# A change to a kernel

A Trainium2 kernel in Tile. Each change is traced through the code before it is run; then its result is given, and at the end why.

## The inputs

From the reference program:

~~~python
D_MODEL = 1024
BATCH = 1
SEQ = 256
DEPTH = 4
GRID_W = 64
CTX_LEN = 256
N_MIXERS = 4
D_FF = 4 * D_MODEL
ALPHA = (2 * DEPTH) ** 0.25
BETA = (8 * DEPTH) ** -0.25
NORM_EPS = 1e-6
ROPE_BASE = 10000.0
QUERY_BLOCK = 128
CHUNK = 64
MLA_HEADS = D_MODEL // 64
MLA_NOPE = 64
MLA_ROPE = 32
MLA_V = 64
MLA_KV_LORA = 4 * MLA_V
MLA_Q_LORA = 3 * MLA_KV_LORA
DIFF_HEAD_DIM = 64
DIFF_HEADS = D_MODEL // (2 * DIFF_HEAD_DIM)
DIFF_WIDTH = DIFF_HEADS * 2 * DIFF_HEAD_DIM
GLA_HEADS = 4
GLA_KEY_DIM = D_MODEL // 2
GLA_VALUE_DIM = D_MODEL
GLA_DK = GLA_KEY_DIM // GLA_HEADS
GLA_DV = GLA_VALUE_DIM // GLA_HEADS
GLA_GATE_RANK = 16
GLA_GATE_NORM = 16.0
GLA_IN_WIDTH = 2 * GLA_KEY_DIM + 2 * GLA_VALUE_DIM + 2 * GLA_GATE_RANK
GDN_HEAD_DIM = 128
GDN_KEY_HEADS = D_MODEL // GDN_HEAD_DIM
GDN_VALUE_HEADS = 2 * GDN_KEY_HEADS
GDN_KEY_DIM = GDN_KEY_HEADS * GDN_HEAD_DIM
GDN_VALUE_DIM = GDN_VALUE_HEADS * GDN_HEAD_DIM
GDN_CONV = 5
N_A = (DEPTH + 3) // 4
N_B = (DEPTH + 2) // 4
~~~

The reference program's inputs, by name, type and shape:

~~~text
x: float32 [1, 256, 1024]
c: float32 [1, 1024]
ctx: float32 [1, 256, 1024]
c_ctx: float32 [1024]
ada_w: float32 [4, 1024, 6144]
ada_b: float32 [4, 6144]
ln1_g: float32 [4, 1024]
ln1_b: float32 [4, 1024]
ln2_g: float32 [4, 1024]
ln2_b: float32 [4, 1024]
mlp_w1: float32 [4, 1024, 4096]
mlp_w2: float32 [4, 4096, 1024]
mla_w_in: float32 [1, 1024, 1056]
mla_q_norm: float32 [1, 768]
mla_kv_norm: float32 [1, 256]
mla_w_qb: float32 [1, 768, 1536]
mla_w_kvb: float32 [1, 256, 2048]
mla_w_out: float32 [1, 1024, 1024]
diff_w_in: float32 [1, 1024, 3072]
diff_lambda_q1: float32 [1, 64]
diff_lambda_k1: float32 [1, 64]
diff_lambda_q2: float32 [1, 64]
diff_lambda_k2: float32 [1, 64]
diff_subln: float32 [1, 128]
diff_w_out: float32 [1, 1024, 1024]
gla_w_in: float32 [1, 1024, 3104]
gla_gate_w_fwd: float32 [1, 16, 512]
gla_gate_b_fwd: float32 [1, 512]
gla_gate_w_bwd: float32 [1, 16, 512]
gla_gate_b_bwd: float32 [1, 512]
gla_norm: float32 [1, 256]
gla_w_out: float32 [1, 1024, 1024]
gdn_w_in: float32 [1, 1024, 6208]
gdn_conv_w: float32 [1, 5, 4096]
gdn_a_log_fwd: float32 [1, 16]
gdn_dt_bias_fwd: float32 [1, 16]
gdn_a_log_bwd: float32 [1, 16]
gdn_dt_bias_bwd: float32 [1, 16]
gdn_norm: float32 [1, 128]
gdn_w_out: float32 [1, 2048, 1024]
~~~

## The kernel

This version passes the check below. Parts that the changes do not touch are left out, as marked.

~~~python
import math
from contextlib import ExitStack
import numpy as np
import concourse.bass as bass
import concourse.tile as tile
from concourse import mybir
from concourse._compat import with_exitstack
F32 = mybir.dt.float32
F32R = mybir.dt.float32r
U32 = mybir.dt.uint32
AF = mybir.ActivationFunctionType
ALU = mybir.AluOpType
AX = mybir.AxisListType
PSUM = bass.MemoryType.PSUM
D = 1024
S = 256
T2 = 512
DEPTH = 4
FF = 4096
ALPHA = (2 * DEPTH) ** 0.25
EPS = 1e-6
KT = D // 128
LAT = (0, S)
CTX = (S, T2)
class Cols:
    def __init__(self):
        self.at, self.n = {}, 0
    def add(self, name, n):
# ... lines 29 to 31 left out
for _n, _w in [("c", 8), ("c_ctx", 8), ("ada_b", 192), ("ln1_g", 32), ("ln1_b", 32), ("ln2_g", 32), ("ln2_b", 32),
               ("mla_q_norm", 6), ("mla_kv_norm", 2), ("diff_subln", 1), ("gla_norm", 2), ("gdn_norm", 1), ("gdn_conv", 160)]:
    COLS.add(_n, _w)
def _cols(v):
    return np.asarray(v).reshape(-1, 128).T
def _wa(w, kc=8):
    k, f = w.shape
    w = w.reshape(k // (128 * kc), kc, 128, f // 128, 128)
    return np.ascontiguousarray(w.transpose(3, 0, 2, 1, 4)).reshape(f // 128, k // (128 * kc), 128, kc * 128)
def _wb(w):
    k, f = w.shape
    w = w.reshape(k // 256, 2, 128, f // 512, 512)
    return np.ascontiguousarray(w.transpose(3, 0, 2, 1, 4)).reshape(f // 512, k // 256, 128, 1024)
def _rope(dim):
    n_freq = dim // 4
    f = np.float32(10000.0) ** (-np.arange(n_freq, dtype=np.float32) / np.float32(n_freq))
    tok = np.arange(S)
    ang = np.concatenate([np.outer(f, (tok // 64).astype(np.float32)), np.outer(f, (tok % 64).astype(np.float32))], 0)
    p = np.arange(128)
    ang = ang[(p % dim) // 2].astype(np.float32)
    sign = np.where(p % 2 == 0, -1.0, 1.0).astype(np.float32)[:, None]
    return [np.cos(ang), np.sin(ang) * sign]
def _layout(x):
    g = {k: np.asarray(v) for k, v in x.items()}
    g["gdn_conv"] = g["gdn_conv_w"][0]
    o = {}
    o["hT"] = np.concatenate([g["x"][0].T.reshape(KT, 128, S), g["ctx"][0].T.reshape(KT, 128, S)], 2)
    o["cols"] = np.concatenate([_cols(g[n]) for n in COLS.at], 1)
    a = g["ada_w"].reshape(DEPTH, KT, 128, 3, 2048)
    o["ada"] = a.transpose(0, 3, 1, 2, 4)
    o["w1"] = np.stack([_wa(g["mlp_w1"][i]) for i in range(DEPTH)])
    o["w2"] = np.stack([_wa(g["mlp_w2"][i]) for i in range(DEPTH)])
    w = g["mla_w_in"][0]
    o["mla_in"] = _wa(np.concatenate([w[:, 768:1024]] + [w[:, 1024:1056]] * 4 + [w[:, :768]], 1))
    w = g["mla_w_qb"][0].reshape(768, 16, 96)
    o["mla_qb"] = _wa(np.concatenate([w[:, :, :64].reshape(768, 1024), w[:, :, 64:].reshape(768, 512)], 1), 6)
# ... lines 68 to 72 left out
    o["diff_qk"] = np.stack([_wa(w[:, :1024])[:, 0], _wa(w[:, 1024:2048])[:, 0]], 1)
    o["diff_v"] = _wb(w[:, 2048:])
    o["diff_out"] = _wa(g["diff_w_out"][0])
    o["lam"] = np.stack([g["diff_lambda_q1"][0], g["diff_lambda_q2"][0], g["diff_lambda_k1"][0], g["diff_lambda_k2"][0]])
    w = g["gla_w_in"][0]
    o["gla_qk"] = np.stack([_wa(w[:, :512])[:, 0], _wa(w[:, 512:1024])[:, 0]], 1)
# ... lines 79 to 81 left out
    wg = np.zeros((33, 2, 512), np.float32)
    for e, d in enumerate(("fwd", "bwd")):
# ... lines 84 to 88 left out
    o["gdn_q"], o["gdn_k"], o["gdn_v"], o["gdn_z"] = (
# ... lines 90 to 92 left out
    o["gdn_out"] = w.transpose(0, 3, 2, 1, 4).reshape(4, 4, 128, 1024)
    gp = np.stack([np.stack([g[f"gdn_{n}_{d}"][0] for d in ("fwd", "bwd")]) for n in ("a_log", "dt_bias")])
    o["gdn_gate"] = np.concatenate([np.repeat(gp[None], 64, 0), np.repeat(gp[None, :, ::-1], 64, 0)], 0)
    t, c = np.arange(128)[:, None], np.arange(128)[None]
# ... lines 97 to 102 stand in the diff
    same = t // 64 == c // 64
    o["tri"] = np.stack([(t <= c) & same, (t > c) & same, (t >= c) & same, (t < c) & same, t <= c, t >= c],
                        1).astype(np.float32)
    o["rope"] = np.concatenate(_rope(32) + _rope(64), 1)
    o["swap"] = np.eye(128, dtype=np.float32)[np.arange(128) ^ 1]
    o["ident"] = np.eye(128, dtype=np.float32)
    return {k: np.ascontiguousarray(v) for k, v in o.items()}
class Trunk:
    def __init__(self, ctx, tc, ins, out, layers=(0, 1, 2, 3), mixers=(0, 1, 2, 3), last=DEPTH - 1):
        self.ctx, self.tc, self.nc, self.I, self.out = ctx, tc, tc.nc, ins, out
        self.layers, self.mixers, self.last = layers, mixers, last
        nc = self.nc
        pool = lambda name, bufs, **k: ctx.enter_context(tc.tile_pool(name=name, bufs=bufs, **k))
        self.const = pool("const", 1)
        self.big = pool("big", 1)
        self.wraw = pool("wraw", 2)
        self.tmp = pool("tmp", 4)
        self.acc = pool("acc", 4, space=PSUM)
        self.st = pool("st", 2, space=PSUM)
        self.ax = pool("ax", 2, space=PSUM)
        nc.scalar.preload_act_table_set("natural_log_exp_and_others")
        c = self.const
        self.cols = c.tile([128, COLS.n], F32, name="cols")
        nc.sync.dma_start(self.cols, ins["cols"])
# ... lines 127 to 130 left out
        self.epsc = c.tile([128, 1], F32, name="epsc")
        nc.vector.memset(self.epsc, EPS)
        self.one = c.tile([128, 1], F32, name="one")
        nc.vector.memset(self.one, 1.0)
        self.z = self.big.tile([128, KT, T2], F32, name="z")
    def open_u(self, pool, t=T2):
        p = pool("u", 1)
        self.uh = p.tile([128, KT, t], F32R, name="uh")
        self.ul = p.tile([128, KT, t], F32R, name="ul")
    def col(self, name, i=0, n=None):
        a, w = COLS.at[name]
        n = w if n is None else n
        return self.cols[:, a + i:a + i + n]
    def weights(self, src, width=1024):
# ... lines 145 to 149 left out
        nc.scalar.copy(hi[:, :width], raw[:, :width])
# ... lines 151 to 155 left out
        mm(ps, lhsT=ah, rhs=bl, start=start, stop=False)
        mm(ps, lhsT=ah, rhs=bh, start=False, stop=False)
        mm(ps, lhsT=al, rhs=bh, start=False, stop=stop)
    def proj(self, blocks, n=T2, t0=0, kc=8, x=None, outer=False):
        xh, xl = x or (self.uh, self.ul)
        sl = slice(t0, t0 + n)
        if outer:
# ... lines 163 to 168 left out
            yield from pss
            return
        for b in blocks:
# ... lines 172 to 176 left out
            yield ps
    def silu_small(self, out, x, w):
        nc = self.nc
        e = self.tmp.tile([128, w], F32, name="se")
        nc.scalar.activation(e, x, AF.Exp, scale=-1.0)
# ... lines 182 to 184 left out
    def ada_prepare(self):
# ... lines 186 to 188 left out
        self.sT = self.first.tile([128, KT, 32], F32, name="sT")
        nc.vector.memset(self.sT, 0.0)
        self.silu_small(self.sT[:, :, 0], self.col("c"), KT)
        self.silu_small(self.sT[:, :, 1], self.col("c_ctx"), KT)
    def ada(self, i):
        nc = self.nc
        mods = self.const.tile([128, 48, 2], F32, name=f"mods{i % 2}")
        for grp in range(3):
            ps = self.ax.tile([128, 512], F32, name="ax")
            for k in range(KT):
                ws = []
                for half in range(2):
                    w = self.adap.tile([128, 1024], F32, name="adaw")
                    nc.sync.dma_start(w, self.I["ada"][i, grp, k, :, 1024 * half:1024 * half + 1024])
                    ws.append(w)
                for b in range(4):
                    nc.tensor.matmul(ps[32 * b:32 * b + 32, :], lhsT=self.sT[:, k, :],
                                     rhs=ws[b // 2][:, 512 * (b % 2):512 * (b % 2) + 512], start=k == 0, stop=k == KT - 1)
            y = self.tmp.tile([128, 512], F32, name="t512")
            nc.scalar.copy(y, ps)
            tr = self.ax.tile([128, 512], F32, name="ax")
# ... lines 210 to 212 left out
            for r in range(2):
                nc.vector.tensor_tensor(mods[:, 16 * grp:16 * grp + 16, r].rearrange("p (g s) -> p g s", g=4),
                                        v[:, :, :, r],
                                        self.col("ada_b", 48 * i + 16 * grp, 16).rearrange("p (g s) -> p g s", g=4),
                                        op=ALU.add)
        self.mods = getattr(self, "mods", {})
        self.mods[i] = mods
    def coef(self, i, sub, r):
# ... lines 221 to 224 left out
        a = self.const.tile([128, 8], F32, name=f"cA{sub}{r}")
        b = self.const.tile([128, 8], F32, name=f"cB{sub}{r}")
# ... lines 227 to 229 left out
        else:
            gn, bn, j = ("ln1_g", "ln1_b", i) if sub else ("ln2_g", "ln2_b", i - 1)
            g, be = self.col(gn, 8 * j, 8), self.col(bn, 8 * j, 8)
            nc.vector.scalar_tensor_tensor(a, sc, 1.0, g, op0=ALU.add, op1=ALU.mult)
            nc.vector.scalar_tensor_tensor(b, sc, 1.0, be, op0=ALU.add, op1=ALU.mult)
# ... lines 235 to 237 left out
    def alpha(self, i, sub):
        nc = self.nc
        gn, bn, j = ("ln1_g", "ln1_b", i) if sub else ("ln2_g", "ln2_b", i - 1)
        g = self.const.tile([128, 8], F32, name=f"aG{sub}")
        b = self.const.tile([128, 8], F32, name=f"aB{sub}")
        nc.vector.tensor_scalar_mul(g, self.col(gn, 8 * j, 8), -0.5 * ALPHA)
        nc.vector.tensor_scalar_mul(b, self.col(bn, 8 * j, 8), ALPHA)
        return g, b
    def ln_add(self, d, t):
# ... lines 247 to 254 left out
        if d == 3:
            cp = self.st.tile([128, T2], F32, name="st")
# ... lines 257 to 261 left out
        for e in range(0 if d == 3 else d, d + 1):
            nc.vector.tensor_sub(z[:, e, :t], z[:, e, :t], self.cs[:, :t])
            sq = self.s2 if e == 0 else self.tmp.tile([128, T2], F32, name="t512")
            nc.scalar.square(sq[:, :t], z[:, e, :t])
# ... lines 266 to 268 left out
            nc.vector.tensor_add(self.s2[:, :t], self.s2[:, :t], sq[:, :t])
    def ln_finish(self, t):
        nc = self.nc
        m = self.st.tile([128, T2], F32, name="st")
        nc.tensor.matmul(m[:, :t], lhsT=self.ones, rhs=self.s1[:, :t], start=True, stop=True)
        q = self.st.tile([128, T2], F32, name="st")
        nc.tensor.matmul(q[:, :t], lhsT=self.ones, rhs=self.s2[:, :t], start=True, stop=True)
        mean = self.big.tile([128, T2], F32, name="mean")
        nc.scalar.mul(mean[:, :t], m[:, :t], 1.0 / D)
        v = self.tmp.tile([128, T2], F32, name="t512")
        nc.vector.tensor_mul(v[:, :t], mean[:, :t], mean[:, :t])
        nc.vector.scalar_tensor_tensor(v[:, :t], q[:, :t], 1.0 / D, v[:, :t], op0=ALU.mult, op1=ALU.subtract)
        rstd = self.big.tile([128, T2], F32, name="rstd")
        self.rsqrt(rstd[:, :t], v[:, :t])
        return mean, rstd
    def rsqrt(self, out, x):
        nc = self.nc
        nc.scalar.activation(out, x, AF.Ln, bias=self.epsc)
        nc.scalar.activation(out, out, AF.Exp, scale=-0.5)
        w = self.tmp.tile([128, T2], F32, name="t512")[:, :out.shape[1]]
        nc.scalar.square(w, out)
        nc.vector.scalar_tensor_tensor(w, x, EPS, w, op0=ALU.add, op1=ALU.mult)
        nc.vector.scalar_tensor_tensor(out, w, 3.0, out, op0=ALU.subtract, op1=ALU.mult)
    def normed(self, d, t, mean, rstd):
        nc = self.nc
        n = self.tmp.tile([128, T2], F32, name="t512")
        nc.vector.tensor_sub(n[:, :t], self.z[:, d, :t], mean[:, :t])
        nc.vector.tensor_mul(n[:, :t], n[:, :t], rstd[:, :t])
        return n
    def enter(self, i, sub, t, stats):
        nc = self.nc
        streams = [LAT, CTX][:1 if t == S else 2]
        co = [self.coef(i, sub, r) for r in range(len(streams))]
# ... lines 302 to 304 left out
        for d in range(KT):
            if first:
                n = self.z[:, d, :]
            else:
                n = self.normed(d, t, *stats)
            u = self.tmp.tile([128, T2], F32, name="t512")
            for (a, b), (ca, cb, _) in zip(streams, co):
                nc.vector.tensor_scalar(u[:, a:b], n[:, a:b], ca[:, d:d + 1], cb[:, d:d + 1], op0=ALU.mult, op1=ALU.add)
            nc.scalar.copy(self.uh[:, d, :t], u[:, :t])
# ... lines 314 to 316 left out
            else:
                nc.scalar.activation(self.z[:, d, :t], n[:, :t], AF.Identity, scale=ag[:, d:d + 1], bias=ab[:, d:d + 1])
        self.gates = [g for _, _, g in co]
    def residual(self, d, ps, t):
        nc = self.nc
        for (a, b), g in zip([LAT, CTX][:1 if t == S else 2], self.gates):
            nc.vector.scalar_tensor_tensor(self.z[:, d, a:b], ps[:, a:b], g[:, d:d + 1], self.z[:, d, a:b],
                                           op0=ALU.mult, op1=ALU.add)
    def mlp(self, i, t):
        nc = self.nc
        with self.tc.tile_pool(name=f"hid{i}", bufs=1) as hp:
            for blk in range(4):
                hh = hp.tile([128, 8, T2], F32R, name="hh")
                hl = hp.tile([128, 8, T2], F32R, name="hl")
                for g in range(2):
                    blocks = [self.I["w1"][i, blk * 8 + g * 4 + j, 0] for j in range(4)]
                    for j, ps in enumerate(self.proj(blocks, n=t, outer=blk == 0 and g == 0)):
                        f = g * 4 + j
                        r = self.tmp.tile([128, T2], F32, name="t512")
                        nc.scalar.activation(r[:, :t], ps[:, :t], AF.Relu)
                        nc.vector.tensor_mul(r[:, :t], r[:, :t], r[:, :t])
                        nc.scalar.copy(hh[:, f, :t], r[:, :t])
                        nc.vector.tensor_sub(hl[:, f, :t], r[:, :t], hh[:, f, :t].bitcast(F32))
                for d in range(KT):
# ... lines 341 to 348 left out
    def split(self, hi, lo, x):
        self.nc.scalar.copy(hi, x)
        self.nc.vector.tensor_sub(lo, x, hi.bitcast(F32))
    def rsqrt_sum(self, out, s, n, t):
        nc = self.nc
        ps = self.st.tile([128, T2], F32, name="st")
        nc.tensor.matmul(ps[:, :t], lhsT=self.ones, rhs=s, start=True, stop=True)
        nc.scalar.mul(s, ps[:, :t], 1.0 / n)
        self.rsqrt(out, s)
    def rope(self, x, swapped, tab, out):
        nc = self.nc
        ps = self.ax.tile([128, T2], F32, name="ax")
# ... lines 361 to 365 left out
    def softmax(self, p, ps, n, scale):
# ... lines 367 to 369 left out
        nc.vector.tensor_scalar_mul(m[:, 1:2], m[:, 0:1], -scale)
        nc.scalar.activation(p[:, :n], ps[:, :n], AF.Exp, scale=scale, bias=m[:, 1:2], accum_out=m[:, 2:3])
        nc.vector.reciprocal(m[:, 3:4], m[:, 2:3])
        return m[:, 3:4]
    def out_proj(self, blocks, t, kc=8):
        for d, ps in enumerate(self.proj(blocks, n=t, kc=kc)):
            self.residual(d, ps, t)
            self.ln_add(d, t)
    def mixer0(self, i):
        nc, I = self.nc, self.I
        with ExitStack() as ctx:
            pool = lambda n, b, **k: ctx.enter_context(self.tc.tile_pool(name=n, bufs=b, **k))
            big, vp, gen = pool("mla", 1), pool("mlav", 2), pool("mlag", 12)
            self.sm = pool("mlas", 8)
            rows = lambda: gen.tile([128, T2], F32, name="row")
# ... lines 385 to 389 left out
            def latent(blocks, dst, gain, n):
                raw = []
                ss = rows()
                for j, ps in enumerate(self.proj(blocks)):
# ... lines 394 to 396 left out
                    sq = ss if j == 0 else self.tmp.tile([128, T2], F32, name="t512")
# ... lines 398 to 414 left out
            scale = 96 ** -0.5
# ... lines 416 to 435 left out
                    ol = self.st.tile([128, T2], F32, name="st")
                    oc = self.st.tile([128, T2], F32, name="st")
# ... lines 438 to 453 left out
                            tp = self.ax.tile([128, T2], F32, name="ax")
# ... lines 455 to 475 left out
        ps = [self.acc.tile([128, T2], F32, name="acc") for _ in range(4)]
# ... lines 477 to 486 left out
    def mixer1(self, i):
        nc, I = self.nc, self.I
        lam0 = 0.8 - 0.6 * math.exp(-0.3 * i)
        with ExitStack() as ctx:
            pool = lambda n, b, **k: ctx.enter_context(self.tc.tile_pool(name=n, bufs=b, **k))
            big, gen = pool("diff", 1), pool("diffg", 12)
            self.sm = pool("diffs", 8)
            rows = lambda: gen.tile([128, T2], F32, name="row")
# ... lines 495 to 514 left out
            scale = 64 ** -0.5
            def finish(h):
                sq, rs = rows(), rows()
# ... lines 518 to 552 left out
                        tp = self.ax.tile([128, T2], F32, name="ax")
# ... lines 554 to 558 left out
                    op = self.st.tile([128, T2], F32, name="st")
# ... lines 560 to 567 left out
    def mixer2(self, i):
        nc, I = self.nc, self.I
        with ExitStack() as ctx:
            pool = lambda n, b, **k: ctx.enter_context(self.tc.tile_pool(name=n, bufs=b, **k))
            big, vp, gen = pool("gla", 1), pool("glav", 2), pool("glag", 13)
            sm, sp = pool("glas", 4), pool("glast", 3)
            rows = lambda: gen.tile([128, T2], F32, name="row")
# ... lines 575 to 596 left out
            for h in range(4):
# ... lines 598 to 615 left out
                for e in range(2):
# ... lines 617 to 638 left out
                    sc = self.ax.tile([128, T2], F32, name="ax")
# ... lines 640 to 653 left out
                    sf, ss = first, second
# ... lines 655 to 662 left out
                    kt = self.ax.tile([128, T2], F32, name="ax")
# ... lines 664 to 667 left out
                    st, prev = {}, None
# ... lines 669 to 672 left out
                        up = self.st.tile([128, T2], F32, name="st")
# ... lines 674 to 686 left out
                for tt in (2, 3, 0, 1):
# ... lines 688 to 694 left out
                    sq = self.tmp.tile([128, T2], F32, name="t512")
                    nc.scalar.activation(sq[:, :256], op[:, :256], AF.Square, accum_out=ss4[:, tt:tt + 1])
                rs = sm.tile([128, 4], F32, name="rs")
# ... lines 698 to 702 left out
                for j in range(2):
                    tp = self.ax.tile([128, T2], F32, name="ax")
# ... lines 705 to 707 left out
                    nc.scalar.activation(o[:, 2 * h + j], tp, AF.Copy, scale=gain[:, j:j + 1])
            for f, ps in enumerate(self.proj([I["gla_g"][f] for f in range(8)])):
                sg = self.tmp.tile([128, T2], F32, name="t512")
# ... lines 711 to 714 left out
            self.out_proj([I["gla_out"][d, 0] for d in range(KT)], T2)
    STEPS = ((0, 0), (1, 0), (1, 1), (0, 1))
    def gdn_gates(self, big, rows):
        nc, I = self.nc, self.I
# ... lines 719 to 725 left out
        ps = self.acc.tile([128, T2], F32, name="acc")
# ... lines 727 to 730 left out
        self.stored(lambda o, x: nc.scalar.copy(o, x), ba[0:64], ps[0:64], 2)
        tp = self.ax.tile([128, T2], F32, name="ax")
# ... lines 733 to 743 left out
        bc = lambda n: gate[:, n:n + 1].to_broadcast([128, 4, 2, 16])
        nc.vector.tensor_tensor(x[1], x[1], bc(1), op=ALU.add)
        e, d, y = (big.tile([128, 128], F32, name=f"gt{j}") for j in range(3))
        nc.vector.tensor_scalar_min(d, a, 0.0)
        nc.vector.scalar_tensor_tensor(e, d, 2.0, a, op0=ALU.mult, op1=ALU.subtract)
# ... lines 749 to 753 left out
        nc.vector.tensor_scalar(y, e, 1.0 / 17, 1.0 / 15, op0=ALU.mult, op1=ALU.add)
# ... lines 755 to 757 left out
        nc.vector.scalar_tensor_tensor(y, y, 2.0, d, op0=ALU.mult, op1=ALU.mult)
        nc.vector.scalar_tensor_tensor(y, a, 0.0, y, op0=ALU.max, op1=ALU.add)
        nc.scalar.activation(gate[:, 0], gate[:, 0], AF.Exp)
        nc.vector.tensor_scalar_mul(gate[:, 0], gate[:, 0], -1.0)
        nc.vector.tensor_tensor(x[1], y.rearrange("p (t c h) -> p t c h", t=4, c=2), bc(0), op=ALU.mult)
# ... lines 763 to 776 left out
        for p in range(2):
            nc.vector.tensor_tensor(self.bd[:, p], self.bd[:, p], beta[:, :, p], op=ALU.mult)
# ... lines 779 to 781 left out
    def stored(f, out, x, streams):
        o = out[:, :S * streams].rearrange("p (s w a i) -> p a s w i", w=2, a=2, i=64)
        x = x[:, :S * streams].rearrange("p (s t) -> p s t", t=S)
        for a, v in enumerate((x[:, :, 0:128], x[:, :, 128:256][:, :, ::-1])):
            f(o[:, a], v.rearrange("p s (w i) -> p s w i", w=2))
    @staticmethod
    def tile_of(x, t):
        return x[:, 128 * t:128 * t + 128]
    def half_of(self, x, t, h):
        return x[:, 128 * t + 64 * h:128 * t + 64 * h + 64]
# ... lines 792 to 823 stand in the diff
            nc.vector.tensor_tensor(gm3, self.mask[:, p:p + 1].to_broadcast([128, 8, 64]),
                                    self.g[:, t, p, 8 * grp:8 * grp + 8].unsqueeze(2).to_broadcast([128, 8, 64]), op=ALU.mult)
            dp = self.acc.tile([128, T2], F32, name="acc")
            for h in range(8):
                for a in range(2):
                    r = slice(64 * a, 64 * a + 64)
# ... lines 830 to 842 stand in the diff
            yield
        lu = lm.rearrange("p t h c -> p (t h) c")
        four = lambda: self.x4.tile([128, 32, 32], F32, name="x4")
        xc, x, v = four(), four(), four()
        for q in range(4):
            b = 32 * (q % 2)
            nc.scalar.copy(xc[32 * q:32 * q + 32], lu[32 * q:32 * q + 32, :, b:b + 32])
        sw = lambda a: a.rearrange("p x y -> p y x")
        low = sw if p == 1 else (lambda a: a)
        nc.vector.transpose(out=low(x), in_=sw(xc))
# ... lines 853 to 859 stand in the diff
            w = tmp[:, :n * m].rearrange("p (i c) -> p i c", c=m)
            nc.vector.tensor_tensor(w, x[:, j + 1:, j:j + 1].to_broadcast([128, n, m]), v[:, j:j + 1, :m].to_broadcast([128, n, m]), op=ALU.mult)
            nc.vector.tensor_tensor(v[:, j + 1:, :m], v[:, j + 1:, :m], w, op=ALU.subtract)
            cost += 0.12 + 0.0021 * n * m
            if cost > 1.0:
                cost = 0.0
                yield
# ... lines 867 to 869 left out
        yield
# ... lines 871 to 873 left out
        for a in range(2):
            for b in range(2):
                nc.scalar.copy(uc[quad(a, b), :, 32 * b:32 * b + 32], un[quad(a, b)])
# ... lines 877 to 880 left out
        yield
        for u0 in (0, 16):
            yp = self.ax.tile([128, T2], F32, name="ax")
            zp = self.ax.tile([128, T2], F32, name="ax")
# ... lines 885 to 888 left out
            nc.scalar.copy(y[:, u0:u0 + 16].rearrange("p u c -> p (u c)"), yp)
            yield
# ... lines 891 to 893 left out
                    nc.tensor.matmul(zp[quad(a, k), 32 * u:32 * u + 32], lhsT=y[r, u0 + u], rhs=un[r, u0 + u], start=True, stop=True)
            for a in range(2):
                nc.scalar.mul(uc[quad(a, k), u0:u0 + 16, 32 * (1 - k):32 * (1 - k) + 32],
                              zp[quad(a, k)].rearrange("p (u c) -> p u c", c=32), -1.0)
# ... lines 898 to 911 stand in the diff
        for t in range(4):
            ps = self.acc.tile([128, T2], F32, name="acc")
            for j in range(4):
                k = self.kT[4 * grp + j]
# ... lines 916 to 919 left out
            nc.scalar.copy(self.kk[t].rearrange("p k c -> p (k c)"), ps[:, :256])
# ... lines 921 to 923 left out
            for j in range(4):
                for a in range(2):
                    nc.tensor.matmul(ps[64 * a:64 * a + 64, 64 * j:64 * j + 64], lhsT=self.half_of(self.kT[4 * grp + j], t, a),
                                     rhs=self.half_of(self.qT(4 * grp + j), t, a), start=True, stop=True)
            for p in range(2):
                self.kq[p, t] = self.kkp.tile([128, 4, 64], F32, name=f"kq{p}{t}")
                nc.vector.tensor_tensor(self.kq[p, t], ps[:, :256].rearrange("p (k c) -> p k c", k=4),
                                        self.mask[:, 2 + p:3 + p].to_broadcast([128, 4, 64]), op=ALU.mult)
    def qT(self, h):
        return self.z[:, h, S:]
    def gdn_value(self, h):
        nc, I = self.nc, self.I
        (ps,) = self.proj([I["gdn_v"][h]])
# ... lines 937 to 939 left out
        tp = self.ax.tile([128, T2], F32, name="ax")
# ... lines 941 to 943 left out
        nc.scalar.copy(v, tp)
        nc.sync.dma_start(self.spill[f"v{h // 4}"][:, :, h % 4], v.rearrange("p (t d) -> p t d", t=4))
    def gdn_gate(self, h):
        nc, I = self.nc, self.I
# ... lines 948 to 951 left out
    def gdn_chain(self, sub):
        nc = self.nc
        grp, ho = sub // 2, 4 * (sub % 2)
# ... lines 955 to 958 left out
        st = [self.stp.tile([128, 4, 128], F32, name="S") for _ in range(2)]
        row = [slice(64 * a, 64 * a + 64) for a in range(2)]
        hv = lambda j: slice(4 * sub + j, 4 * sub + j + 1)
        for stream in (1, 0):
# ... lines 963 to 965 left out
            for p in range(2):
                uc.append(self.ucp.tile([128, 2, 4, 64], F32, name="uc"))
                src = self.spill[f"uc{grp}{p}"].rearrange("p (t h) c -> p t h c", t=4)
                nc.sync.dma_start(uc[p], src[:, 2 * stream:2 * stream + 2, ho:ho + 4])
                if stream == 0:
                    at.append(self.atp.tile([128, 2, 4, 64], F32, name="at"))
                    nc.sync.dma_start(at[p], self.spill[f"at{grp}{p}"].rearrange("p t (h c) -> p t h c", h=8)[:, :, ho:ho + 4])
            kt = self.ktk.tile([128, 2, 2, 128], F32, name="kt")
            tp = self.ax.tile([128, T2], F32, name="ax")
            for j in range(2):
                for w in range(2):
                    nc.tensor.transpose(tp[:, 256 * w + 128 * j:256 * w + 128 * j + 128],
                                        self.tile_of(self.kT[2 * sub + j], 2 * stream + w), self.ident)
            nc.scalar.copy(kt.rearrange("p w j d -> p (w j d)"), tp)
            for step, (w, p) in enumerate(self.STEPS):
# ... lines 981 to 983 left out
                def state_times(x):
                    ps = self.acc.tile([128, T2], F32, name="acc")
                    for j in range(2):
                        for a in range(2):
                            nc.tensor.matmul(ps[row[a], 256 * j:256 * j + 256], lhsT=self.half_of(x(2 * sub + j), t, a),
                                             rhs=flat(st[dirn[a]][:, 2 * j:2 * j + 2]), start=True, stop=True)
                    return quad(ps)
                r = v[:, w]
                if not start:
                    ks = state_times(lambda h: self.kT[h])
                    r = quad(self.rows())
                    for j in range(4):
                        nc.vector.scalar_tensor_tensor(r[:, j], ks[:, j], self.neg[:, p, t, hv(j)], v[:, w, j], op0=ALU.mult, op1=ALU.add)
                vn = quad(self.ax.tile([128, T2], F32, name="ax"))
# ... lines 998 to 1009 left out
                if not ends:
                    ups = [quad(self.st.tile([128, T2], F32, name="st")) for _ in range(2)]
                    for j in range(2):
                        for a in range(2):
                            nc.tensor.matmul(flat(ups[a][:, 2 * j:2 * j + 2]), lhsT=kt[row[a], w, j], rhs=flat(vd[row[a], 2 * j:2 * j + 2]),
                                             start=True, stop=True)
                    for a in range(2):
                        s, up = st[dirn[a]], ups[a]
                        if start:
                            nc.scalar.copy(flat(s), flat(up))
                        else:
                            for j in range(4):
                                nc.vector.scalar_tensor_tensor(s[:, j], s[:, j], self.dl[:, a, t, p, hv(j)], up[:, j],
                                                               op0=ALU.mult, op1=ALU.add)
                if stream == 0:
                    av = quad(self.ax.tile([128, T2], F32, name="ax"))
                    for j in range(4):
                        for a in range(2):
                            nc.tensor.matmul(av[row[a], j], lhsT=at[p][row[a], w, j], rhs=va[row[a], j], start=True, stop=True)
                    for j in range(4):
                        if p == 0:
                            nc.scalar.activation(o[:, w, j], qs[:, j], AF.Copy, scale=self.eg[:, p, t, hv(j)])
                        else:
                            nc.vector.scalar_tensor_tensor(o[:, w, j], qs[:, j], self.eg[:, p, t, hv(j)], o[:, w, j], op0=ALU.mult, op1=ALU.add)
                    nc.vector.tensor_add(o[:, w], o[:, w], av)
                yield
    def gdn_finish(self, sub):
        nc, I, o = self.nc, self.I, self.o[sub]
        ss = self.sm.tile([128, 2, 4], F32, name="ss")
        rs = self.sm.tile([128, 2, 4], F32, name="rs")
        sz = self.zp.tile([128, 4, S], F32, name="sz")
        nc.sync.dma_start(sz, self.spill[f"z{sub}"])
        for w in range(2):
            for j in range(4):
                sq = self.tmp.tile([128, T2], F32, name="t512")
                nc.scalar.activation(sq[:, :128], o[:, w, j], AF.Square, accum_out=ss[:, w, j:j + 1])
        f = lambda x: x.rearrange("p w j -> p (w j)")
        nc.vector.tensor_scalar_mul(f(ss), f(ss), 1.0 / 128)
        self.rsqrt(f(rs), f(ss))
        for w in range(2):
            for j in range(4):
                nc.vector.tensor_scalar_mul(o[:, w, j], o[:, w, j], rs[:, w, j:j + 1])
        yield
        yh = self.yp.tile([128, 4, S], F32R, name="yh")
        yl = self.yp.tile([128, 4, S], F32R, name="yl")
        for j in range(4):
            tp = self.ax.tile([128, T2], F32, name="ax")
# ... lines 1057 to 1061 left out
            for a in range(2):
                nc.vector.scalar_tensor_tensor(nat(y, a), v[:, a], self.gnorm, nat(sz[:, j], a), op0=ALU.mult, op1=ALU.mult)
            self.split(yh[:, j], yl[:, j], y[:, :S])
        yield
        for dp in range(4):
# ... lines 1067 to 1075 left out
            yield
    def mixer3(self, i, stats):
        nc = self.nc
        with ExitStack() as ctx:
# ... lines 1080 to 1082 left out
            big, self.ktp = pool("gdn", 1), pool("gdnk", 8)
            dram = pool("gdnd", 1, space=bass.MemoryType.DRAM)
            self.gnorm = big.tile([128, 1], F32, name="gnorm")
            nc.vector.tensor_scalar_mul(self.gnorm, self.col("gdn_norm"), -0.5)
            self.kT, self.o = {}, {}
# ... lines 1088 to 1093 left out
                    self.spill[f"uc{g}{p}"] = dram.tile([128, 32, 64], F32, name=f"uc{g}{p}")
                    self.spill[f"at{g}{p}"] = dram.tile([128, 2, 512], F32, name=f"at{g}{p}")
            with ExitStack() as c1:
                pool = opener(c1)
# ... lines 1098 to 1112 stand in the diff
                        for f, a in l:
                            f(a)
                            yield
                values = lambda a, b: [(self.gdn_value, h) for h in range(a, b)]
                gates = lambda a, b: [(self.gdn_gate, h) for h in range(a, b)]
                def weave(main, side, n):
                    for k, _ in enumerate(main):
                        for _ in range(int((k + 1) * n) - int(k * n)):
                            next(side, None)
                def solves(grp):
                    for p in range(2):
                        yield from self.gdn_solve(grp, p)
# ... lines 1125 to 1133 left out
                s = solves(1)
                weave(jobs(values(8, 16), gates(0, 16)), s, 2.2)
                for _ in s:
                    pass
            with ExitStack() as c2:
                pool = opener(c2)
                self.wsp = pool("wsp3b", 2)
                gen = pool("gdng2", 8)
                self.rows = lambda: gen.tile([128, T2], F32, name="row")
                self.stp, self.op, self.zp, self.yp = pool("gdns", 8), pool("gdno", 4), pool("gdnz", 2), pool("gdny", 1)
                self.vp, self.ktk, self.ucp, self.atp, self.sm = (pool("gdnv", 5), pool("gdnkt", 5), pool("gdnu2", 8),
                                                                  pool("gdna", 4), pool("gdnsm", 2))
                def together(*gens):
                    gens = list(gens)
                    while gens:
                        gens = [g for g in gens if next(g, gens) is not gens]
                def finish(a, b):
                    yield from self.gdn_finish(a)
                    yield from self.gdn_finish(b)
                together(self.gdn_chain(0), self.gdn_chain(1))
                together(self.gdn_chain(2), self.gdn_chain(3), finish(0, 1))
                for _ in finish(2, 3):
                    pass
    def run(self):
        nc = self.nc
        for d in range(KT):
            nc.sync.dma_start(self.z[:, d, :], self.I["hT"][d])
        stats = None
        early = [i for i in self.layers if i < DEPTH - 1]
        with ExitStack() as ctx:
            pool = lambda n, b: ctx.enter_context(self.tc.tile_pool(name=n, bufs=b))
            self.open_u(pool)
            self.wsp = pool("wsp", 5)
            self.adap = pool("adap", 3)
            self.first = pool("first", 1)
            self.ada_prepare()
            self.ada(0)
            for i in early:
                self.enter(i, 0, T2, stats)
                if i in self.mixers:
                    getattr(self, f"mixer{i}")(i)
                else:
                    for d in range(KT):
                        self.ln_add(d, T2)
                stats = self.ln_finish(T2)
                self.enter(i, 1, T2, stats)
                if i + 1 in self.layers:
                    self.ada(i + 1)
                self.mlp(i, T2)
                stats = self.ln_finish(T2)
        t = T2
        if DEPTH - 1 in self.layers:
            i, t = DEPTH - 1, S
            self.mixer3(i, stats)
            with ExitStack() as ctx:
                pool = lambda n, b: ctx.enter_context(self.tc.tile_pool(name=n, bufs=b))
                self.open_u(pool, S)
                self.wsp = pool("wsp4", 6)
                stats = self.ln_finish(t)
                self.enter(i, 1, t, stats)
                self.mlp(i, t)
                stats = self.ln_finish(t)
        g = self.const.tile([128, 8], F32, name="aG0")
        nc.vector.tensor_scalar_mul(g, self.col("ln2_g", 8 * i, 8), -0.5)
        for d in range(KT):
            n = self.normed(d, t, *stats)
            nc.vector.tensor_scalar(n[:, :t], n[:, :t], g[:, d:d + 1], self.col("ln2_b", 8 * i + d, 1),
                                    op0=ALU.mult, op1=ALU.add)
            nc.sync.dma_start(self.out[d, :, :t], n[:, :t])
@with_exitstack
def tile_trunk(ctx, tc, ins, out, **kw):
    Trunk(ctx, tc, ins, out, **kw).run()
def kernel(**inputs):
    import concourse.bacc as bacc
    from concourse.bass_utils import run_bass_kernel_spmd
    nc = bacc.Bacc("TRN2", target_bir_lowering=False, num_devices=1)
    arrays = {f"in_{k}": v for k, v in _layout(inputs).items()}
    ins = {k[3:]: nc.dram_tensor(k, v.shape, mybir.dt.from_np(v.dtype), kind="ExternalInput").ap()
           for k, v in arrays.items()}
    out = nc.dram_tensor("out_hT", (KT, 128, S), F32, kind="ExternalOutput").ap()
# ... lines 1214 to 1216 left out
    got = np.asarray(r.results[0]["out_hT"])
    return np.ascontiguousarray(got.reshape(1, D, S).transpose(0, 2, 1))
~~~

## The check

Each version is built for the chip and then run in the instruction-level simulator with its race detector on. The run must end, and the outputs must be finite and agree with the reference within bounds. A version can fail by a data race, a semaphore race, a deadlock, NaN or inf, wrong values, a read of memory that it has not written, or a refusal by the build. The simulator fills memory that was never written with NaN and refuses most reads of bytes that still belong to an earlier tile. Tile gives a tile its slot at its first write; tiles of one tag take their slots in the order in which the code first writes them, while other ready work may be reordered; a deadlock over slots is found when the kernel is built.

## Change 1, to the kernel above

~~~diff
--- before.py
+++ after.py
@@ -97,6 +97,7 @@
     same = t // 64 == c // 64
     o["gdn_tri"] = np.stack([(t <= c) & same, (t >= c) & same, (t > c) & same, (t < c) & same,
                              (t < 64) & (c >= 0), (t >= 64) & (c >= 0)], 1).astype(np.float32)
+    o["gdn_spread"] = np.repeat((np.eye(6) * np.array([-0.5] * 4 + [-0.5 * 128 ** -0.5] * 2))[:, :, None], 128, 2).astype(np.float32)
     t, c = np.arange(128)[:, None] % 64, np.arange(64)[None]
     o["gdn_mask"] = np.stack([t > c, t < c, t <= c, t >= c], 1).astype(np.float32)
     t, c = np.arange(128)[:, None], np.arange(128)[None]
@@ -792,32 +793,29 @@
     def conv(self, ps, ch, streams):
         nc = self.nc
         n = S * streams
-        xp = self.xp[self.nxp % len(self.xp)]
-        self.nxp += 1
-        x3 = lambda j: xp[:, :streams, j:j + S]
-        nc.scalar.copy(x3(2), ps[:, :n].rearrange("p (s t) -> p s t", t=S))
+        x = ps[:, :n].rearrange("p (s t) -> p s t", t=S)
         y = self.rows()
         y3 = y[:, :n].rearrange("p (s t) -> p s t", t=S)
         w = lambda j: self.col("gdn_conv", 32 * j + ch, 1)
         nc.scalar.activation(y[:, :n], ps[:, :n], AF.Copy, scale=w(2))
         for j in (0, 1, 3, 4):
-            nc.vector.scalar_tensor_tensor(y3, x3(j), w(j), y3, op0=ALU.mult, op1=ALU.add)
+            a, b = max(2 - j, 0), S - max(j - 2, 0)
+            nc.vector.scalar_tensor_tensor(y3[:, :, a:b], x[:, :, a + j - 2:b + j - 2], w(j), y3[:, :, a:b], op0=ALU.mult, op1=ALU.add)
         return y
-    def gdn_key(self, block, ch, streams, scale, out):
+    def gdn_key(self, block, ch, streams):
         nc = self.nc
         n = S * streams
         (ps,) = self.proj([block], n=n)
         y = self.conv(ps, ch, streams)
-        x = self.rows()
+        x, sq = self.xs.tile([128, T2], F32, name="x"), self.rows()
         self.stored(lambda o, i: nc.scalar.activation(o, i, AF.Silu), x, y, streams)
-        sq, rs = self.rows(), self.rows()
         nc.scalar.square(sq[:, :n], x[:, :n])
-        self.rsqrt_sum(rs[:, :n], sq[:, :n], 1, n)
-        nc.vector.scalar_tensor_tensor(out, x[:, :n], -0.5 * scale, rs[:, :n], op0=ALU.mult, op1=ALU.mult)
+        return x, sq
     def gdn_solve(self, grp, p):
         nc = self.nc
         lm = self.lpool.tile([128, 4, 8, 64], F32, name="L")
         at = self.spill[f"at{grp}{p}"]
+        gams = []
         for t in range(4):
             gm = self.rows()
             gm3 = gm.rearrange("p (h s) -> p h s", h=8)
@@ -830,13 +828,15 @@
                     nc.tensor.matmul(dp[r, 64 * h:64 * h + 64], lhsT=gm3[r, h], rhs=self.tri[r, p, r], start=True, stop=True)
             gam = self.rows()
             nc.scalar.activation(gam, dp, AF.Exp)
+            gams.append(gam)
+        yield
+        for t, gam in enumerate(gams):
             if t < 2:
                 w = self.rows()
                 nc.vector.tensor_tensor(w.rearrange("p (k a c) -> p k a c", k=4, a=2),
                                         gam.rearrange("p (k a c) -> p k a c", k=4, a=2),
                                         self.kq[p, t].unsqueeze(2).to_broadcast([128, 4, 2, 64]), op=ALU.mult)
                 nc.sync.dma_start(at[:, t], w)
-            yield
             for h in range(8):
                 nc.vector.scalar_tensor_tensor(lm[:, t, h], gam[:, 64 * h:64 * h + 64], self.beta[:, t, p, 8 * grp + h:8 * grp + h + 1],
                                                self.kk[t][:, h // 2], op0=ALU.mult, op1=ALU.mult)
@@ -853,7 +853,7 @@
         nc.gpsimd.memset(v, 0.0)
         nc.gpsimd.memset(v.rearrange("p i j -> p (i j)")[:, ::33], 1.0)
         yield
-        tmp = self.rows()
+        tmp = self.outer.tile([128, T2], F32, name="outer")
         cost = 0.0
         for j in range(31):
             n, m = 31 - j, j + 1
@@ -898,14 +898,27 @@
             yield
         nc.sync.dma_start(self.spill[f"uc{grp}{p}"], uc)
     def gdn_keys(self, grp):
-        I = self.I
-        for j in range(4):
-            h = 4 * grp + j
-            self.kT[h] = self.ktp.tile([128, T2], F32, name="kT")
-            self.gdn_key(I["gdn_k"][h], 8 + h, 2, 1.0, self.kT[h])
+        nc, I = self.nc, self.I
+        ss = self.st.tile([128, T2], F32, name="st")
+        xs = []
+        for j in range(8):
+            h, key = 4 * grp + j % 4, j < 4
+            n = T2 if key else S
+            x, sq = self.gdn_key(I["gdn_k" if key else "gdn_q"][h], (8 if key else 0) + h, 2 if key else 1)
+            r, c = (j, 0) if key else (4 + (j - 4) // 2, S * (j % 2))
+            nc.tensor.matmul(ss[0:6, c:c + n], lhsT=self.pick[:, 5 - r:11 - r], rhs=sq[:, :n], start=j == 0, stop=j == 7)
+            xs.append((x, r, c, n))
             yield
-            self.gdn_key(I["gdn_q"][h], h, 1, 128 ** -0.5, self.qT(h))
-            yield
+        v, rs = self.rows()[0:6], self.rows()[0:6]
+        nc.scalar.copy(v, ss[0:6])
+        self.rsqrt(rs, v)
+        for j, (x, r, c, n) in enumerate(xs):
+            bc = self.ax.tile([128, T2], F32, name="ax")
+            nc.tensor.matmul(bc[:, :n], lhsT=self.spread[0:6, r], rhs=rs[:, c:c + n], start=True, stop=True)
+            h = 4 * grp + j % 4
+            if j < 4:
+                self.kT[h] = self.ktp.tile([128, T2], F32, name="kT")
+            nc.vector.tensor_mul(self.kT[h] if j < 4 else self.qT(h), x[:, :n], bc[:, :n])
     def gdn_products(self, grp):
         nc = self.nc
         self.kk, self.kq = {}, {}
@@ -1098,15 +1111,15 @@
                 self.open_u(pool)
                 self.wsp = pool("wsp3", 3)
                 self.enter(i, 0, T2, stats)
-                gen = pool("gdng", 15)
+                gen = pool("gdng", 12)
                 self.rows = lambda: gen.tile([128, T2], F32, name="row")
                 self.lpool, self.x4, self.ucp, self.kkp = pool("gdnl", 1), pool("gdnx", 4), pool("gdnu", 1), pool("gdnkk", 1)
-                xp = pool("gdnxp", 1)
-                self.xp = [xp.tile([128, 2, S + 4], F32, name=f"xp{j}") for j in range(2)]
-                self.nxp = 0
-                for x in self.xp:
-                    nc.gpsimd.memset(x[:, :, 0:2], 0.0)
-                    nc.gpsimd.memset(x[:, :, S + 2:S + 4], 0.0)
+                self.xs, self.outer, const = pool("gdnxs", 8), pool("gdnt", 1), pool("gdnc", 1)
+                self.pick = const.tile([128, 11], F32, name="pick")
+                nc.vector.memset(self.pick, 0.0)
+                nc.vector.memset(self.pick[:, 5:6], 1.0)
+                self.spread = const.tile([6, 6, 128], F32, name="spread")
+                nc.sync.dma_start(self.spread, self.I["gdn_spread"])
                 self.gdn_gates(big, self.rows)
                 def jobs(*lists):
                     for l in lists:
~~~

### Trace

1. Hunks in order.
- `_layout` adds `o["gdn_spread"]`: `np.eye(6)` times six scales, repeated to shape (6, 6, 128), float32.
- `conv` drops the padded `self.xp` buffers; the four side taps read the PSUM tile `ps` directly, over trimmed ranges a:b.
- `gdn_key` loses `scale` and `out`; `x` comes from pool `gdnxs`, `sq` from rows, and both are returned. The `rsqrt_sum` call goes.
- `gdn_solve` is split: four `gam` rows are computed and kept in `gams`, then one yield, then the products. `tmp` moves from rows to pool `gdnt`.
- `gdn_keys` gathers eight sums of squares into one `st` PSUM tile, rows 0:6, calls `self.rsqrt` once on six partitions, and broadcasts the result with a matmul against `self.spread` into `ax`.
- `mixer3`: `gdng` 15 to 12, `gdnxp` removed, and `gdnxs` (8), `gdnt` (1), `gdnc` (1) added with `pick` [128, 11] and `spread` [6, 6, 128].

2. `gdn_spread`: does element [k, r, :] hold the scale only at k == r? `np.eye(6) * np.array(...)` scales the columns, so [r, r] is -0.5 for r = 0..3 and -0.5 * 128 ** -0.5 for r = 4, 5. `kernel` makes one DRAM tensor per entry of `_layout` under `k[3:]`, so `self.I["gdn_spread"]` exists, and `nc.sync.dma_start(self.spread, self.I["gdn_spread"])` has (6, 6, 128) on both sides. It is written before any use.

3. `conv` by hand with S = 256. For j = 0, a, b = 2, 256, and x covers 0:254. For j = 1, a, b = 1, 256, and x covers 0:255. For j = 3, a, b = 0, 255, and x covers 1:256. For j = 4, a, b = 0, 254, and x covers 2:256. Output and input widths agree each time, and the missing taps are the zeros of the old padding. The instruction has `x` in PSUM and `y3` in SBUF, one PSUM tensor input, which the Trainium skill's page "PSUM — Partial Sum Buffer" allows. The ScalarE read through `nc.scalar.activation(y[:, :n], ps[:, :n], ...)` and the VectorE reads share a bank, but the first tap needs `y` from that activation, so a tracked dependency separates them.

4. The accumulation in `ss`. `self.pick` is zero except column 5, and `lhsT=self.pick[:, 5 - r:11 - r]` is six columns with the one at index r. j = 0: r = 0, columns 5:11, c = 0, n = 512, start. j = 3: r = 3, columns 2:8, c = 0, n = 512. j = 4: r = 4, c = 0, n = 256. j = 5: r = 4, c = 256. j = 7: r = 5, columns 0:6, c = 256, n = 256, stop. The start at j = 0 writes all 512 columns, so every later matmul adds, and the other rows receive zero. Only one start falls in this bank, so no second one can clear the bits. The skill page says `last_mm` behaves as no flag, so a stop naming only the right half loses nothing on the chip. `ss` holds one of the two `st` slots across yields; the `rsqrt_sum` that took `st` here is gone from `gdn_key`, and the printed `gdn_solve` takes `acc` and `ax`.

5. Are `v` and `rs` legal six-partition operands? `v, rs = self.rows()[0:6], self.rows()[0:6]` gives two [6, 512] views. `nc.scalar.copy(v, ss[0:6])` is [6, 512] to [6, 512]. Fine so far.

6. Next is `self.rsqrt(rs, v)`. The body of `rsqrt` is printed without a gap, and no hunk alters it. Its lines, with out = [6, 512] and x = [6, 512]:
- `nc.scalar.activation(out, x, AF.Ln, bias=self.epsc)`: `epsc` is `c.tile([128, 1], F32, name="epsc")`, passed whole, so a 128-partition bias goes with a 6-partition tensor.
- `nc.scalar.activation(out, out, AF.Exp, scale=-0.5)`: agrees.
- `w = self.tmp.tile([128, T2], F32, name="t512")[:, :out.shape[1]]`: only the free dimension is cut, so w is [128, 512].
- `nc.scalar.square(w, out)`: output [128, 512], input [6, 512].
- `nc.vector.scalar_tensor_tensor(w, x, EPS, w, ...)`: x has 6 partitions, w has 128.
- `nc.vector.scalar_tensor_tensor(out, w, 3.0, out, ...)`: out has 6, w has 128.

7. Could those mismatches be meant or harmless? The other printed calls pass 128-partition tensors, among them `self.rsqrt(rstd[:, :t], v[:, :t])` and `f(rs)` of a [128, 2, 4] tile. The new call is the first one shown with fewer partitions. The SBUF page of the Trainium skill says an instruction carries a single `num_active_channels` count, so an element-wise instruction like this square cannot have 128 output partitions and 6 input partitions. The square has 65536 output elements against 3072 input elements. An element-wise builder has no meaning for that pair, and no broadcast is asked for. The call lies on the unconditional path of `gdn_keys`, after the eighth trip, so it is met while the program is being traced.

8. The remaining places, briefly. `bc` is [128, n] from `lhsT=self.spread[0:6, r]`, [6, 128], and `rs[:, c:c + n]`, [6, n]: contraction 6 on both sides, both starting at partition 0. The sign agrees, because `rsqrt` yields -2 times the wanted value and the spread carries -0.5. `gdnxs` has eight slots for the eight `x` tiles of a group, each freed by its final multiply.

9. Rows: four `gam` tiles of `gdn_solve` stay live over the yield, leaving eight of twelve for the other rows, such as transient `gm`, `w`, `y` and `sq`, each used up soon after its write. The call order around it is partly left out, but no printed line closes a cycle. The `tmp` width: n * m peaks at 16 * 16 = 256, within 512.

10. Space: rows lose 6 KiB and `xp` about 4 KiB, while `x` gains 16 KiB, `outer` 2 KiB, and `pick` plus `spread` about 3 KiB, a growth of some 11 KiB per partition. The total cannot be formed, since parts of `gdn_gates` and of the pools are left out. It is a second possible cause of refusal, not a proven one.

11. Weighing. The tap trimming, the one-hot gather, the spread and the split solve all close. `self.rsqrt(rs, v)` does not: `nc.scalar.square(w, out)` joins 128 partitions with 6, and the bias before it does likewise. It is certain on every schedule and arises before any simulation. If the builder took the count from the output instead, rows 6:128 would be read as other or unwritten data, a lesser possibility. The forecast is a refusal by the build over operand shapes.

Verdict before the run: the build refuses it (chance of passing: 7 in 100).

### Result

The version was refused by the build.

~~~text
AssertionError: activation bias partition size mismatch: AP[0] has 128 partitions, AP[1] has 6 partitions
  line 1200, in run: self.mixer3(i, stats)
  line 1138, in mixer3: for _ in self.gdn_keys(0):
  line 914, in gdn_keys: self.rsqrt(rs, v)
  line 287, in rsqrt: nc.scalar.activation(out, x, AF.Ln, bias=self.epsc)
~~~

## Trying a fix

Step 6 of the trace found this fault. AP[0] with 128 partitions is `self.epsc`; AP[1] with 6 is the `rs` and `v` side of `self.rsqrt(rs, v)`. A repair can cut the bias and the scratch `w` to `out.shape[0]` partitions; inside `rsqrt` that serves every caller.

~~~diff
--- before.py
+++ after.py
@@ -285,7 +285,7 @@
     def rsqrt(self, out, x):
         nc = self.nc
-        nc.scalar.activation(out, x, AF.Ln, bias=self.epsc)
+        nc.scalar.activation(out, x, AF.Ln, bias=self.epsc[:out.shape[0]])
         nc.scalar.activation(out, out, AF.Exp, scale=-0.5)
-        w = self.tmp.tile([128, T2], F32, name="t512")[:, :out.shape[1]]
+        w = self.tmp.tile([128, T2], F32, name="t512")[:out.shape[0], :out.shape[1]]
         nc.scalar.square(w, out)
         nc.vector.scalar_tensor_tensor(w, x, EPS, w, op0=ALU.add, op1=ALU.mult)
~~~

For the new call, all five instructions of `rsqrt` then work on 6 partitions from partition 0; callers with 128 partitions get the same views as before. No tile is added. What the refusal may have hidden is the growth of some 11 KiB per partition, which cannot be totalled from the printed lines, and the order of the twelve row slots with four `gam` tiles held. The gather and the spread agree by hand, so a pass is likelier than not. Chance of passing: 80 in 100.

The patched version was refused by the build.

~~~text
ValueError: Not enough space for pool "gdnt" with 2 kb per partition, max_allocated=0 in MemoryType.SB. There was 0.25 kb per partition left
  Pool allocated at kernel.py:1094
  line 1228, in kernel: tile_trunk(tc, ins, out)
~~~

### A second try, on top of the first

The first fault is gone: the message names no partition mismatch but the space that it hid. Pool `gdnt` needs 2 kb and 0.25 kb is left. `gdng` from 15 to 12 rows frees 6 KiB and the padded `xp` buffers 4.06, while `self.xs`, `pool("gdnxs", 8)`, takes 8 * 2 = 16; `gdnt` adds 2 and `gdnc` about 3.1. If the pools are placed in printed order, about 4.9 KiB is missing. The `gdnxs` part of the line `self.xs, self.outer, const = ...` set it off. A repair must free that much with the eight vectors still live until the shared `rsqrt`. Each ends in its own `kT` tile or `qT(h)` slice, of the same width and unread until scaled, so it can wait there and be multiplied in place. Fewer rows would risk a slot deadlock.

~~~diff
--- before.py
+++ after.py
@@ -803,13 +803,13 @@
             nc.vector.scalar_tensor_tensor(y3[:, :, a:b], x[:, :, a + j - 2:b + j - 2], w(j), y3[:, :, a:b], op0=ALU.mult, op1=ALU.add)
         return y
-    def gdn_key(self, block, ch, streams):
+    def gdn_key(self, block, ch, streams, x):
         nc = self.nc
         n = S * streams
         (ps,) = self.proj([block], n=n)
         y = self.conv(ps, ch, streams)
-        x, sq = self.xs.tile([128, T2], F32, name="x"), self.rows()
+        sq = self.rows()
         self.stored(lambda o, i: nc.scalar.activation(o, i, AF.Silu), x, y, streams)
         nc.scalar.square(sq[:, :n], x[:, :n])
-        return x, sq
+        return sq
     def gdn_solve(self, grp, p):
         nc = self.nc
@@ -905,5 +905,8 @@
             h, key = 4 * grp + j % 4, j < 4
             n = T2 if key else S
-            x, sq = self.gdn_key(I["gdn_k" if key else "gdn_q"][h], (8 if key else 0) + h, 2 if key else 1)
+            if key:
+                self.kT[h] = self.ktp.tile([128, T2], F32, name="kT")
+            x = self.kT[h] if key else self.qT(h)
+            sq = self.gdn_key(I["gdn_k" if key else "gdn_q"][h], (8 if key else 0) + h, 2 if key else 1, x)
             r, c = (j, 0) if key else (4 + (j - 4) // 2, S * (j % 2))
             nc.tensor.matmul(ss[0:6, c:c + n], lhsT=self.pick[:, 5 - r:11 - r], rhs=sq[:, :n], start=j == 0, stop=j == 7)
@@ -916,8 +919,5 @@
             bc = self.ax.tile([128, T2], F32, name="ax")
             nc.tensor.matmul(bc[:, :n], lhsT=self.spread[0:6, r], rhs=rs[:, c:c + n], start=True, stop=True)
-            h = 4 * grp + j % 4
-            if j < 4:
-                self.kT[h] = self.ktp.tile([128, T2], F32, name="kT")
-            nc.vector.tensor_mul(self.kT[h] if j < 4 else self.qT(h), x[:, :n], bc[:, :n])
+            nc.vector.tensor_mul(x[:, :n], x[:, :n], bc[:, :n])
     def gdn_products(self, grp):
         nc = self.nc
@@ -1115,5 +1115,5 @@
                 self.rows = lambda: gen.tile([128, T2], F32, name="row")
                 self.lpool, self.x4, self.ucp, self.kkp = pool("gdnl", 1), pool("gdnx", 4), pool("gdnu", 1), pool("gdnkk", 1)
-                self.xs, self.outer, const = pool("gdnxs", 8), pool("gdnt", 1), pool("gdnc", 1)
+                self.outer, const = pool("gdnt", 1), pool("gdnc", 1)
                 self.pick = const.tile([128, 11], F32, name="pick")
                 nc.vector.memset(self.pick, 0.0)
~~~

The changed pools now take 24 + 2 + about 3.1 = 29.1 KiB where the passing kernel took 30 + 4.06, so space should suffice. The eight `kT` slots serve eight heads, and the in-place multiply has equal input and output ranges, which a tracked dependency orders after the square. Remaining risks are the twelve rows against the left-out lines of `gdn_gates`, and a left-out reader that takes a key before `gdn_keys` has run to its end. Both seem small. Chance of passing: 83 in 100.

The patched version passed the check.

The pass confirms that the cut operands and the freed space are together enough for the check; the patched version was not run on a chip. The patch cures both faults and keeps the single `rsqrt` per group, giving up only the separate `x` tiles. No run tested the in-place hunks apart from the removed pool. The try's "unread until scaled" is too strong: `nc.scalar.square(sq[:, :n], x[:, :n])` reads each tile unscaled, as it must, and it is only the later users that have to find it scaled. That fewer rows "would risk a slot deadlock" rests on left-out lines, and no run tried it.

## Why change 1 failed

The rule of the first refusal comes from its message: an activation's bias must have as many partitions as the tensor it goes with. In the passing kernel the call of `gdn_key` went through `rsqrt_sum` on `rs[:, :n]` and `sq[:, :n]`, which span all partitions, so the fixed sizes in `rsqrt` agreed.

The second refusal has its own rule: the SBUF pools that are open together must fit in the space that a partition has for tiles, each pool taking, for every tag in it, its slots times the size of the largest tile of that tag. Before the change, the normalised key or query was written straight to `out`, and the unscaled `x` was a short-lived row. Gathering eight vectors for one `rsqrt` made them long-lived, and the change gave them a pool of their own beside the tiles in which they end. Writing `x` there at once needs no second copy.

On a chip. The build refuses this version, so no program exists and nothing reaches a chip.

The trace in hindsight. Steps 5 and 6 decided the first refusal: they set the `[6, 512]` views against the printed body of `rsqrt` and named the 128-partition bias and the uncut `w`. Step 11 put the square ahead in the wording but also named the bias, which is the line the build met. Step 7 expected the builder to refuse such pairs; the message confirms it for the bias only. Step 10 kept the space open as a second possible cause, and the first try's run bore it out: with the shapes mended, the build stopped at `gdnt`. The growth of some 11 KiB was recounted rightly, and the patched version, without `gdnxs`, fits.

To carry over. When a change calls an existing helper on a slice of fewer partitions, read the helper's body for operands it supplies itself, such as a whole `[128, 1]` bias or a scratch tile cut only along the free dimension, and check that each has the slice's partition count. When it also keeps more tiles live, total the pools, and look for a final tile in which each value can wait.
